# Expert-weight prefetch in the MoE stage: three spare landing areas, a new load order and slot arithmetic, and later gather steps

A Trainium2 kernel in raw Bass, reviewed for correctness before it was run.

## The reference

~~~python
import math
import jax, jax.numpy as jnp
from jax import lax
import numpy as np
D_MODEL = 1024
BATCH = 1
SEQ = 256
DEPTH = 1
EPS = 1e-5
NEG_INF = -1e30
A_HEADS = 8
A_HEAD_DIM = 64
A_WIDTH = A_HEADS * A_HEAD_DIM
A_PATTERNS = ((128, 1), (512, 4), (2048, 16))
A_QBLOCK = 64
B_HEADS = 8
B_NOPE = 64
B_ROPE = 32
B_V = 64
B_WIDTH = B_HEADS * B_V
Q_LORA = 256
KV_LORA = 128
ROPE_THETA = 10000.0
B_QBLOCK = 128
OFF_QA = 0
OFF_KA = OFF_QA + A_WIDTH
OFF_VA = OFF_KA + A_WIDTH
OFF_CQ = OFF_VA + A_WIDTH
OFF_CKV = OFF_CQ + Q_LORA
OFF_KR = OFF_CKV + KV_LORA
OFF_GA = OFF_KR + B_ROPE
OFF_GB = OFF_GA + D_MODEL
IN_COLS = OFF_GB + D_MODEL
N_EXPERTS = 32
TOP_K = 4
D_EXPERT = D_MODEL
SWIGLU_LIMIT = 7.0
SWIGLU_ALPHA = 1.702
MOE_BLOCK = 256
kernel_name = "hybrid_dilated_mla_moe_encoder"
def rmsnorm(x, g):
    xf = x.astype(jnp.float32)
    y = xf * lax.rsqrt(jnp.mean(xf * xf, axis=-1, keepdims=True) + EPS)
    return (y * g.astype(jnp.float32)).astype(x.dtype)
def alibi_slopes(n_heads):
    return 2.0 ** (-8.0 * (jnp.arange(n_heads, dtype=jnp.float32) + 1.0) / n_heads)
def dilated_pattern(q, k, v, window, dilation, slopes):
    B, S, H, Dh = q.shape
    hw = window // (2 * dilation)
    L = S // dilation
    nb = -(-L // A_QBLOCK)
    Lp = nb * A_QBLOCK
    W = A_QBLOCK + 2 * hw
    def strided(t):
        return t.reshape(B, L, dilation, H, Dh).transpose(0, 2, 1, 3, 4)
    qs = jnp.pad(strided(q), ((0, 0), (0, 0), (0, Lp - L), (0, 0), (0, 0)))
    kpad = ((0, 0), (0, 0), (hw, Lp - L + hw), (0, 0), (0, 0))
    ks = jnp.pad(strided(k), kpad)
    vs = jnp.pad(strided(v), kpad)
    qb = qs.reshape(B, dilation, nb, A_QBLOCK, H, Dh)
    kidx = jnp.arange(nb)[:, None] * A_QBLOCK + jnp.arange(W)[None, :]
    kb = ks[:, :, kidx]
    vb = vs[:, :, kidx]
    qpos = jnp.arange(nb)[:, None] * A_QBLOCK + jnp.arange(A_QBLOCK)[None, :]
    kpos = kidx - hw
    rel = kpos[:, None, :] - qpos[:, :, None]
    valid = (jnp.abs(rel) <= hw) & (kpos[:, None, :] >= 0) & (kpos[:, None, :] < L)
    dist = (jnp.abs(rel) * dilation).astype(jnp.float32)
    bias = -slopes[None, :, None, None] * dist[:, None, :, :]
    s = jnp.einsum('bdnqhe,bdnkhe->bdnhqk', qb, kb).astype(jnp.float32) * (A_HEAD_DIM ** -0.5)
    s = jnp.where(valid[:, None], s + bias, NEG_INF)
    m = jnp.max(s, axis=-1, keepdims=True)
    p = jnp.exp(s - m)
    l = jnp.sum(p, axis=-1)
    o = jnp.einsum('bdnhqk,bdnkhe->bdnqhe', (p / l[..., None]).astype(v.dtype), vb).astype(jnp.float32)
    lse = m[..., 0] + jnp.log(l)
    o = o.reshape(B, dilation, Lp, H, Dh)[:, :, :L].transpose(0, 2, 1, 3, 4).reshape(B, S, H, Dh)
    lse = lse.transpose(0, 1, 2, 4, 3).reshape(B, dilation, Lp, H)[:, :, :L]
    lse = lse.transpose(0, 2, 1, 3).reshape(B, S, H)
    return o, lse
def dilated_mixture(q, k, v):
    slopes = alibi_slopes(A_HEADS)
    outs, lses = [], []
    for window, dilation in A_PATTERNS:
        o, lse = dilated_pattern(q, k, v, window, dilation, slopes)
        outs.append(o)
        lses.append(lse)
    w = jax.nn.softmax(jnp.stack(lses, axis=0), axis=0)
    o = jnp.sum(w[..., None] * jnp.stack(outs, axis=0), axis=0)
    B, S = q.shape[0], q.shape[1]
    return o.reshape(B, S, A_WIDTH).astype(q.dtype)
def rope(x, cos, sin):
    xf = x.astype(jnp.float32)
    half = xf.shape[-1] // 2
    x1, x2 = xf[..., :half], xf[..., half:]
    return jnp.concatenate([x1 * cos - x2 * sin, x2 * cos + x1 * sin], axis=-1).astype(x.dtype)
def mla(c_q_raw, c_kv_raw, k_rope_raw, g_q, g_kv, w_uq, w_uk, w_uv):
    B, S, _ = c_q_raw.shape
    c_q = rmsnorm(c_q_raw, g_q)
    q = jnp.einsum('bsr,rhe->bshe', c_q, w_uq)
    q_nope, q_rope = q[..., :B_NOPE], q[..., B_NOPE:]
    c_kv = rmsnorm(c_kv_raw, g_kv)
    k_nope = jnp.einsum('bsr,rhe->bshe', c_kv, w_uk)
    v = jnp.einsum('bsr,rhe->bshe', c_kv, w_uv)
    pos = jnp.arange(S, dtype=jnp.float32)
    inv_freq = ROPE_THETA ** (-jnp.arange(0, B_ROPE, 2, dtype=jnp.float32) / B_ROPE)
    ang = pos[:, None] * inv_freq[None, :]
    cos, sin = jnp.cos(ang), jnp.sin(ang)
    q_rope = rope(q_rope, cos[None, :, None], sin[None, :, None])
    k_rope = rope(k_rope_raw, cos[None], sin[None])
    scale = (B_NOPE + B_ROPE) ** -0.5
    nb = S // B_QBLOCK
    qn = q_nope.reshape(B, nb, B_QBLOCK, B_HEADS, B_NOPE).transpose(1, 0, 2, 3, 4)
    qr = q_rope.reshape(B, nb, B_QBLOCK, B_HEADS, B_ROPE).transpose(1, 0, 2, 3, 4)
    def attend(blk):
        qn_b, qr_b = blk
        s = (jnp.einsum('bqhe,bkhe->bhqk', qn_b, k_nope)
             + jnp.einsum('bqhe,bke->bhqk', qr_b, k_rope)).astype(jnp.float32) * scale
        p = jax.nn.softmax(s, axis=-1)
        return jnp.einsum('bhqk,bkhe->bqhe', p.astype(v.dtype), v)
    o = lax.map(attend, (qn, qr))
    return o.transpose(1, 0, 2, 3, 4).reshape(B, S, B_WIDTH)
def moe(h, w_router, b_router, w_gu, b_gu, w_down, b_down):
    B, S, D = h.shape
    T = B * S
    xt = h.reshape(T, D)
    logits = (xt @ w_router + b_router).astype(jnp.float32)
    top_v, top_i = lax.top_k(logits, TOP_K)
    gates = jax.nn.softmax(top_v, axis=-1)
    N = T * TOP_K
    e_flat = top_i.reshape(N).astype(jnp.int32)
    tok_flat = (jnp.arange(N, dtype=jnp.int32) // TOP_K).astype(jnp.int32)
    g_flat = gates.reshape(N)
    order = jnp.argsort(e_flat)
    e_sorted = e_flat[order]
    counts = jnp.bincount(e_flat, length=N_EXPERTS).astype(jnp.int32)
    padded = (counts + MOE_BLOCK - 1) // MOE_BLOCK * MOE_BLOCK
    start = jnp.cumsum(counts) - counts
    pend = jnp.cumsum(padded)
    pstart = pend - padded
    rank = jnp.arange(N, dtype=jnp.int32) - start[e_sorted]
    dest = pstart[e_sorted] + rank
    NP = N + N_EXPERTS * MOE_BLOCK
    row_tok = jnp.full((NP,), T, dtype=jnp.int32).at[dest].set(tok_flat[order])
    row_w = jnp.zeros((NP,), jnp.float32).at[dest].set(g_flat[order])
    nblk = NP // MOE_BLOCK
    blk_start = jnp.arange(nblk, dtype=jnp.int32) * MOE_BLOCK
    blk_e = jnp.minimum(jnp.sum(pend[None, :] <= blk_start[:, None], axis=1), N_EXPERTS - 1).astype(jnp.int32)
    x_pad = jnp.concatenate([xt, jnp.zeros((1, D), xt.dtype)], axis=0)
    xb = x_pad[row_tok].reshape(nblk, MOE_BLOCK, D)
    def expert_block(args):
        xblk, e = args
        gu = xblk @ w_gu[e] + b_gu[e]
        gate = jnp.minimum(gu[:, :D_EXPERT], SWIGLU_LIMIT)
        up = jnp.clip(gu[:, D_EXPERT:], -SWIGLU_LIMIT, SWIGLU_LIMIT)
        act = (up + 1.0) * (gate * jax.nn.sigmoid(SWIGLU_ALPHA * gate))
        return act @ w_down[e] + b_down[e]
    yb = lax.map(expert_block, (xb, blk_e)).reshape(NP, D)
    out = jnp.zeros((T + 1, D), jnp.float32).at[row_tok].add(row_w[:, None] * yb.astype(jnp.float32))
    return out[:T].reshape(B, S, D).astype(h.dtype)
def setup_inputs(seed: int = 0) -> dict:
    key = jax.random.key(seed)
    ks = jax.random.split(key, 20)
    n = jax.random.normal
    f = jnp.float32
    return {
        "x": n(ks[0], (BATCH, SEQ, D_MODEL), f),
        "norm1_g": 1.0 + 0.02 * n(ks[1], (DEPTH, D_MODEL), f),
        "w_in": n(ks[2], (DEPTH, D_MODEL, IN_COLS), f) * D_MODEL ** -0.5,
        "q_a_norm_g": 1.0 + 0.02 * n(ks[3], (DEPTH, Q_LORA), f),
        "kv_a_norm_g": 1.0 + 0.02 * n(ks[4], (DEPTH, KV_LORA), f),
        "w_uq": n(ks[5], (DEPTH, Q_LORA, B_HEADS, B_NOPE + B_ROPE), f) * Q_LORA ** -0.5,
        "w_uk": n(ks[6], (DEPTH, KV_LORA, B_HEADS, B_NOPE), f) * KV_LORA ** -0.5,
        "w_uv": n(ks[7], (DEPTH, KV_LORA, B_HEADS, B_V), f) * KV_LORA ** -0.5,
        "w_a_out": n(ks[8], (DEPTH, A_WIDTH, D_MODEL), f) * A_WIDTH ** -0.5,
        "w_b_out": n(ks[9], (DEPTH, B_WIDTH, D_MODEL), f) * B_WIDTH ** -0.5,
        "w_o": n(ks[10], (DEPTH, D_MODEL, D_MODEL), f) * D_MODEL ** -0.5,
        "norm2_g": 1.0 + 0.02 * n(ks[11], (DEPTH, D_MODEL), f),
        "w_router": n(ks[12], (DEPTH, D_MODEL, N_EXPERTS), f) * D_MODEL ** -0.5,
        "b_router": 0.01 * n(ks[13], (DEPTH, N_EXPERTS), f),
        "w_gate_up": n(ks[14], (DEPTH, N_EXPERTS, D_MODEL, 2 * D_EXPERT), f) * D_MODEL ** -0.5,
        "b_gate_up": 0.02 * n(ks[15], (DEPTH, N_EXPERTS, 2 * D_EXPERT), f),
        "w_down": n(ks[16], (DEPTH, N_EXPERTS, D_EXPERT, D_MODEL), f) * D_EXPERT ** -0.5,
        "b_down": 0.02 * n(ks[17], (DEPTH, N_EXPERTS, D_MODEL), f),
        "final_g": 1.0 + 0.02 * n(ks[18], (D_MODEL,), f),
    }
def reference(x, norm1_g, w_in, q_a_norm_g, kv_a_norm_g, w_uq, w_uk, w_uv, w_a_out, w_b_out, w_o,
              norm2_g, w_router, b_router, w_gate_up, b_gate_up, w_down, b_down, final_g):
    B, S, D = x.shape
    for l in range(DEPTH):
        h = rmsnorm(x, norm1_g[l])
        z = h @ w_in[l]
        qa = z[..., OFF_QA:OFF_KA].reshape(B, S, A_HEADS, A_HEAD_DIM)
        ka = z[..., OFF_KA:OFF_VA].reshape(B, S, A_HEADS, A_HEAD_DIM)
        va = z[..., OFF_VA:OFF_CQ].reshape(B, S, A_HEADS, A_HEAD_DIM)
        o_a = dilated_mixture(qa, ka, va)
        o_b = mla(z[..., OFF_CQ:OFF_CKV], z[..., OFF_CKV:OFF_KR], z[..., OFF_KR:OFF_GA],
                  q_a_norm_g[l], kv_a_norm_g[l], w_uq[l], w_uk[l], w_uv[l])
        gate_a = jax.nn.sigmoid(z[..., OFF_GA:OFF_GB])
        gate_b = jax.nn.sigmoid(z[..., OFF_GB:IN_COLS])
        merged = gate_a * (o_a @ w_a_out[l]) + gate_b * (o_b @ w_b_out[l])
        x = x + merged @ w_o[l]
        h2 = rmsnorm(x, norm2_g[l])
        x = x + moe(h2, w_router[l], b_router[l], w_gate_up[l], b_gate_up[l], w_down[l], b_down[l])
    return rmsnorm(x, final_g)
_drawn_inputs = setup_inputs
def setup_inputs(seed=0):
    import zlib
    import numpy as np
    out = dict(_drawn_inputs(seed))
    spreads = {}
    factors = {'q_a_norm_g': 8.0,
     'kv_a_norm_g': 5.21,
     'b_gate_up': 5.153,
     'b_down': 24.136,
     'final_g': 24.584,
     'norm2_g': 3.252,
     'b_router': 4.075}
    for name, (base, spread) in spreads.items():
        noise = np.random.default_rng([zlib.crc32(name.encode()), seed]).standard_normal(out[name].shape)
        drawn = base * np.exp(spread * noise) if base else spread * noise
        out[name] = __import__('jax').numpy.asarray(drawn.astype(out[name].dtype))
    for name, factor in factors.items():
        out[name] = (out[name] * factor).astype(out[name].dtype)
    return out
~~~

## The kernel before

This version passed the check below.

Parts that the change does not touch are left out, as marked.

~~~python
import math
from contextlib import ExitStack
import numpy as np
import concourse.bass as bass
from concourse import mybir
F32 = mybir.dt.float32
I32 = mybir.dt.int32
ALU = mybir.AluOpType
ACT = mybir.ActivationFunctionType
AX_X = mybir.AxisListType.X
P = 128
D = 1024
SEQ = 256
TT = SEQ // P
KT = D // P
EPS = 1e-5
HEADS = 8
HD = 64
AW = HEADS * HD
NOPE, ROPE = 64, 32
QK_B = NOPE + ROPE
Q_RANK, KV_RANK = 256, 128
LATENT = Q_RANK + KV_RANK + ROPE
OFF_LATENT = 3 * AW
OFF_GATES = OFF_LATENT + LATENT
SCALE_A = HD ** -0.5
SCALE_B = QK_B ** -0.5
PATTERNS = ((128, 1), (512, 4), (2048, 16))
NEG = -1e30
BIG = 3e38
E = 32
TOP = 4
F = D
LIMIT, ALPHA = 7.0, 1.702
CAP = 64
ROUNDS = SEQ // CAP
BANK = 512
WARM_UP = 0
SLOT = 2048
RING = 16
FRONT = [("latent", 2), ("qk", 4), ("v", 2), ("uq", 1), ("uk", 1), ("uv", 1), ("gates", 8), ("out", 4), ("wo", 4)]
FIRST = {}
for _name, _n in FRONT:
    FIRST[_name] = sum(n for _, n in FRONT[:len(FIRST)])
N_FRONT = sum(n for _, n in FRONT)
UP_SLOTS = KT
DOWN_SLOTS = KT // 2
PER_EXPERT = UP_SLOTS + DOWN_SLOTS
SPARE = 2
UNROLL = RING // math.gcd(RING, PER_EXPERT)
TURNS = UNROLL * PER_EXPERT // RING
def constants():
    p = np.arange(P)
    ident = np.eye(P)
    inv = 10000.0 ** (-np.arange(0, ROPE, 2, dtype=np.float32) / ROPE)
    ang = np.arange(SEQ, dtype=np.float32)[:, None] * inv[None, :].astype(np.float32)
    cos, sin = np.cos(ang), np.sin(ang)
    rope_cos = np.concatenate([cos, cos], 1).reshape(TT, P, ROPE).transpose(1, 0, 2).reshape(P, -1)
    rope_sin = np.concatenate([sin, -sin], 1).reshape(TT, P, ROPE).transpose(1, 0, 2).reshape(P, -1)
    slot = np.arange(CAP)
    none = np.full(CAP, -5 * SEQ)
    slots = np.tile(np.concatenate([slot, none, none, slot]), (P, 1))
    before = (p[:, None] < p[None, :]).astype(np.float32)
    ones = np.ones((P, P))
    fold = np.tile(np.eye(E), (P // E, 1))
    delta = p[:, None] - (np.arange(SEQ + P)[None, :] - P)
    dist = np.abs(delta)
    count = sum(((delta % d == 0) & (dist <= w // 2)).astype(int) for w, d in PATTERNS)
    log_count = np.where(count > 0, np.log(np.maximum(count, 1)), NEG)
    parts = {"ident": ident, "cos": rope_cos, "sin": rope_sin, "slots": slots, "before": before,
             "ones": ones, "fold": fold, "dist": dist, "log_count": log_count}
    at, place = 0, {}
# ... lines 73 to 76 left out
def build(nc, x, norm1_g, w_in, q_a_norm_g, kv_a_norm_g, w_uq, w_uk, w_uv, w_a_out, w_b_out, w_o,
          norm2_g, w_router, b_router, w_gate_up, b_gate_up, w_down, b_down, final_g, table, out):
    place = constants()[1]
    table_width = sum(n for _, n in place.values())
    fixed_width = place["dist"][0]
    with ExitStack() as ctx:
        def sb(name, shape, dt=F32):
            return ctx.enter_context(nc.sbuf_tensor(name, shape, dt))
        def sem(name):
            return ctx.enter_context(nc.semaphore(name))
        ring = sb("ring", [P, RING, SLOT])
        xrow = sb("xrow", [P, TT, D])
        const = sb("const", [P, fixed_width])
        g1 = sb("g1", [P, KT])
# ... lines 91 to 124 left out
        kTb = view("a", 2048, HEADS, SEQ)
        qb = xrow[:, :, 0:HEADS * QK_B]
        kcat = view("g", 0, TT, HEADS, QK_B)
        cn = view("g", 1536, TT, Q_RANK + KV_RANK)
# ... lines 129 to 142 left out
        gate_c, up_c, sig, act_v = (view("g", 512 * n, BANK) for n in range(4))
        x_e = view("g", 2048, BANK)
        xT_e = view("g", 2560, 2, BANK)
        actT = view("g", 3584, BANK)
        gf = view("s", 0, D)
        y_e = view("s", 1024, BANK)
        pick = view("s", 1536, 2, TT, CAP)
        expert_row = view("s", 1792, 2, CAP)
        part_rows = view("s", 1920, TT, P)
        gated = view("o", 0, 2, TT, 4 * CAP)
        gatedT = view("o", 1024, 2, 4, P)
        bias_a = view("o", 1024, 2, SEQ + P)
        dist = arena["t"][:, 0:SEQ + P]
        log_count = arena["t"][:, SEQ + P:2 * (SEQ + P)]
        def cst(name):
            a, n = place[name]
            return const[:, a:a + n]
        ident = cst("ident")
        cos2 = cst("cos").rearrange("p (t n) -> p t n", t=TT)
        sin2 = cst("sin").rearrange("p (t n) -> p t n", t=TT)
        slots, before, ones, fold = (cst(n) for n in ("slots", "before", "ones", "fold"))
        spare = ((view("a", 3072, D), view("s", 0, D)), (xrow[:, 0, :], xrow[:, 1, :]))
        ps = ctx.enter_context(nc.psum_tensor("ps", [P, 8, BANK], F32))
        GATE, UP, Y, MIX = 4, 5, 6, 7
        s_g1, s_g2c = sem("g1_loaded"), sem("g2_col_loaded")
        s_x, s_ident, s_const, s_tab, s_small, s_mid = (sem("x_loaded0"), sem("x_loaded1")), sem("ident_loaded"), sem("const_loaded"), sem("table_loaded"), sem("small_loaded"), sem("mid_loaded")
        s_xagain = sem("x_again")
        s_bias, s_gf = sem("bias_loaded"), sem("final_g_loaded")
        spared, opened = (sem("spare_loaded0"), sem("spare_loaded1")), sem("sums_opened")
        loaded = [sem(f"slot_loaded{s}") for s in range(RING)]
        freed = sem("ring_freed")
        squares, power, ms = sem("squares"), sem("power"), sem("mean_squares")
        xs_ready, hT_ps, hT_v, hT_a = sem("xs_ready"), sem("hT_ps"), sem("hT_vector"), sem("hT_scalar")
        zeroed, cleared = sem("zeroed"), sem("cleared")
        lat_sq, cn_ready, kr_ready = sem("latent_squares"), sem("cn_ready"), sem("kr_ready")
        q_ready, k_ready = sem("q_ready"), sem("k_ready")
        cT_ps, cT_ready = sem("cT_ps"), sem("cT_ready")
        va_ready = sem("va_ready")
        uq_half, qb_ready, kvb_ready = sem("uq_half"), sem("qb_ready"), sem("kvb_ready")
        roped, pool_step = sem("roped"), sem("pool_step")
        biased = sem("scores_bias_ready")
        s_done, max_ready, dve_step = sem("scores_done"), sem("max_ready"), sem("dve_step")
        exp_done, probs_ready = sem("exp_done"), sem("probs_ready")
        pT_ps, pT_ready, pv_done, o_ready = sem("probsT_ps"), sem("probsT_ready"), sem("pv_done"), sem("o_ready")
        bT_ps, bq_ready, bk_ready = sem("bT_ps"), sem("bq_ready"), sem("bk_ready")
        gz_ready, gates_on = sem("gate_z_ready"), sem("gates_on")
        ab_done, merged = sem("ab_done"), sem("merged")
        wo_done = sem("wo_done")
        x2_ready, x2_sq, h2_ready = sem("x2_ready"), sem("x2_squares"), sem("h2_ready")
        x2T_ps, x2T_v, x2T_a = sem("x2T_ps"), sem("x2T_vector"), sem("x2T_scalar")
# ... lines 193 to 200 left out
        first_rows = sem("first_rows")
        clamped2, raised, scattered = sem("clamped_up"), sem("raised"), sem("scattered")
        v_loaded, v_pick, v_gathered, v_xe, v_xTd, v_xT, v_gTd, v_gT = (sem("over_" + n) for n in (
            "loaded", "pick", "gathered", "xe", "xT_done", "xT", "gatedT_done", "gatedT"))
        v_up, v_cl, v_sig, v_act, v_aTd, v_aT, v_yd, v_y = (sem("over_" + n) for n in (
            "up_done", "clamped", "sig", "act", "actT_done", "actT", "y_done", "y"))
        v_gate, v_cl2, v_raised = sem("over_gate_done"), sem("over_clamped_up"), sem("over_raised")
        fin_sq, fin_ready, s_out = sem("fin_squares"), sem("fin_ready"), sem("stored")
        x_rows = x[0].rearrange("(t p) d -> p t d", p=P)
        out_rows = out[0].rearrange("(t p) d -> p t d", p=P)
        win = w_in[0].rearrange("(k p) n -> p k n", p=P)
        up_rows = w_gate_up[0].rearrange("e (k p) n -> p (e k) n", p=P)
        down_rows = w_down[0].rearrange("e (k p) n -> p (e k) n", p=P)
        ab_rows = [w[0].rearrange("(k p) n -> p k n", p=P) for w in (w_a_out, w_b_out)]
        wo_rows = w_o[0].rearrange("(k p) n -> p k n", p=P)
        def slot(n, *shape):
            v = ring[:, n % RING, 0:int(np.prod(shape))]
            if len(shape) == 2:
                v = v.rearrange("p (a b) -> p a b", a=shape[0])
            return v
        def place_of(n, first):
            r = n if first and n < N_FRONT + RING else n - SPARE
            return r % RING, r // RING + 1
        def through(name):
            return FIRST[name] + dict(FRONT)[name]
        block = ctx.enter_context(nc.Block())
        @block.sync
        def _(sp):
            front = []
            for n in range(2):
                front.append((slot(n, 4, LATENT), win[:, 4 * n:4 * n + 4, OFF_LATENT:OFF_GATES]))
            for n in range(4):
                front.append((slot(FIRST["qk"] + n, 2, 2 * AW), win[:, 2 * n:2 * n + 2, 0:2 * AW]))
            for n in range(2):
                front.append((slot(FIRST["v"] + n, 4, AW), win[:, 4 * n:4 * n + 4, 2 * AW:3 * AW]))
            front.append((slot(FIRST["uq"], 2, HEADS * QK_B), w_uq[0].rearrange("(k p) h e -> p k (h e)", p=P)))
            front.append((slot(FIRST["uk"], HEADS * NOPE), w_uk[0].rearrange("p h e -> p (h e)")))
            front.append((slot(FIRST["uv"], HEADS * HD), w_uv[0].rearrange("p h e -> p (h e)")))
            for n in range(8):
                a = OFF_GATES + n * 2 * P
                front.append((slot(FIRST["gates"] + n, KT, 2 * P), win[:, :, a:a + 2 * P]))
            for half in range(2):
                for m in range(2):
                    front.append((slot(FIRST["out"] + 2 * half + m, 4, BANK),
                                  ab_rows[m][:, :, half * BANK:(half + 1) * BANK]))
            for n in range(4):
                front.append((slot(FIRST["wo"] + n, 2, D), wo_rows[:, 2 * n:2 * n + 2, :]))
            for t in range(TT):
                sp.dma_start(xrow[:, t:t + 1, :], x_rows[:, t:t + 1, :]).then_inc(s_x[t], 16)
            with nc.allow_non_contiguous_dma(reason="norm weights as columns, 1k words"):
                sp.dma_start(g1[:, :], norm1_g[0].rearrange("(k p) -> p k", p=P)).then_inc(s_g1, 16)
            for n, (dst, src) in enumerate(front):
                if n >= RING:
                    sp.wait_ge(freed, n - RING + 1)
                sp.dma_start(dst, src).then_inc(loaded[n % RING], 16)
            def expert_load(i, n, out_to=None):
                u, j = divmod(n - N_FRONT, PER_EXPERT)
                if j < UP_SLOTS:
                    src = up_rows[:, bass.ds(i * (UNROLL * KT) + (u * KT + j), 1), :]
                else:
                    src = down_rows[:, bass.ds(i * (UNROLL * KT) + (u * KT + 2 * (j - UP_SLOTS)), 2), :]
                if out_to is None:
                    at = place_of(n, isinstance(i, int))[0]
                    dst = ring[:, at:at + 1, :] if j < UP_SLOTS else slot(at, 2, D)
                    sp.dma_start(dst, src).then_inc(loaded[at], 16)
                else:
                    for part, dst in enumerate(out_to):
                        sp.dma_start(dst, src[:, 0, part * D:(part + 1) * D]).then_inc(spared[n % 2], 16)
            for n in range(N_FRONT, N_FRONT + UNROLL * PER_EXPERT):
                if n < N_FRONT + RING:
                    sp.wait_ge(freed, n - RING + 1)
                    expert_load(0, n)
                elif n < N_FRONT + RING + SPARE:
                    if n == N_FRONT + RING + 1:
                        sp.wait_ge(opened, 1)
                    expert_load(0, n, spare[n - N_FRONT - RING])
                else:
                    sp.wait_ge(freed, n - RING + 1 - (SPARE if n < N_FRONT + RING + SPARE + RING else 0))
                    expert_load(0, n)
            sp.wait_ge(freed, N_FRONT + RING + SPARE)
            sp.dma_start(gf[:, :], final_g.rearrange("(a d) -> a d", a=1).to_broadcast([P, D])).then_inc(s_gf, 16)
            with sp.Fori(1, E // UNROLL) as i:
                for n in range(N_FRONT, N_FRONT + UNROLL * PER_EXPERT):
                    sp.wait_ge(freed, i * (UNROLL * PER_EXPERT) + (n - RING + 1))
                    expert_load(i, n)
            sp.wait_ge(freed, N_FRONT + E * PER_EXPERT)
            sp.wait_ge(over_ready, 1)
            any_over = sp.value_load(over[0:1, ROUNDS * E:ROUNDS * E + 1])
            with sp.If(any_over > 0):
                done = sp.alloc_register("over_done_sp")
                sp.reg_mov(done, 0)
                with sp.Fori(1, ROUNDS) as r:
                    with sp.Fori(0, E) as e:
                        need = sp.value_load(over[0:1, bass.ds(r * E + e, 1)])
                        with sp.If(need > 0):
                            k = sp.snap(done)
                            row = sp.snap(e * KT)
                            sp.reg_add(done, done, 1)
                            sp.wait_ge(scattered, k + 1)
                            for j in range(UP_SLOTS):
                                sp.dma_start(ring[:, j:j + 1, :], up_rows[:, bass.ds(row + j, 1), :]).then_inc(v_loaded, 16)
# ... lines 302 to 307 left out
        def _(pool):
# ... lines 309 to 318 left out
            def turn(rows, a, b, heads):
                nonlocal steps
                half = ROPE // 2
                if heads:
                    c, s = (t.unsqueeze(2).to_broadcast([P, TT, HEADS, ROPE]) for t in (cos2, sin2))
                else:
                    c, s = cos2, sin2
                pool.tensor_tensor(a, rows, c, ALU.mult).then_inc(pool_step, 1)
# ... lines 327 to 341 left out
            for k in range(HEADS):
                if k >= 2:
                    pool.wait_ge(max_ready, k - 1)
                pool.tensor_scalar(bias_a[:, k % 2, :], dist, -2.0 ** (-8.0 * (k + 1) / HEADS), None, ALU.mult).then_inc(pool_step, 1)
                steps += 1
                pool.wait_ge(pool_step, steps)
                pool.tensor_tensor(bias_a[:, k % 2, :], bias_a[:, k % 2, :], log_count, ALU.add).then_inc(biased, 1)
            pool.wait_ge(qb_ready, 2)
            turn(qb.rearrange("p t (h e) -> p t h e", h=HEADS)[:, :, :, NOPE:QK_B], rope_a, rope_b, True).then_inc(roped, 1)
            pool.wait_ge(s_done, 2 * HEADS)
            pool.memset(up_bias, 0.0).then_inc(cleared, 1)
# ... lines 353 to 364 left out
        def _(act):
            act.dma_start(ident, table[:, 0:P]).then_inc(s_ident, 16)
            for t in range(TT):
                act.wait_ge(s_x[t], 16)
# ... lines 369 to 386 left out
            for t in range(TT):
                act.wait_ge(freed, through("latent"))
                act.activation(cn[:, t, 0:Q_RANK], ps[:, 4 + t, 0:Q_RANK], ACT.Square, accum_out=sums[:, 4 + t:5 + t])
                act.activation(cn[:, t, Q_RANK:], ps[:, 4 + t, Q_RANK:Q_RANK + KV_RANK], ACT.Square,
                               accum_out=sums[:, 6 + t:7 + t]).then_inc(lat_sq, 1)
            act.wait_ge(freed, through("qk"))
            act.wait_ge(hT_ps, 4)
            for j in range(2):
# ... lines 395 to 407 left out
            exps(1)
            act.wait_ge(freed, through("v"))
            for t in range(TT):
                last = act.activation(va[:, t, :], ps[:, 6 + t, :], ACT.Copy)
            last.then_inc(va_ready, 1)
            for p in range(HEADS // 2):
# ... lines 414 to 418 left out
                if p < 2:
                    act.wait_ge(*((uq_half, 1), (freed, through("uq")))[p])
                    act.activation(qb[:, p, 0:5 * QK_B], ps[:, 6, 0:5 * QK_B], ACT.Copy)
                    act.activation(qb[:, p, 5 * QK_B:], ps[:, 7, 0:3 * QK_B], ACT.Copy).then_inc(qb_ready, 1)
                else:
                    act.wait_ge(freed, through(("uk", "uv")[p - 2]))
                    for t in range(TT):
                        if p == 2:
# ... lines 427 to 434 left out
            act.wait_ge(bT_ps, HEADS)
            act.dma_start(xrow[:, :, :], x_rows).then_inc(s_xagain, 16)
            exps(HEADS)
            exps(HEADS + 1)
# ... lines 439 to 465 left out
            act.activation(warm[:, 1:2], eps[:, 0:1], ACT.Sigmoid)
            def take_mix(dst):
                return act.activation(dst, ps[:, MIX, :], ACT.Copy)
            act.wait_ge(gathered, 1)
# ... lines 470 to 474 left out
            with act.Fori(0, E // UNROLL) as i:
                for u in range(UNROLL):
# ... lines 477 to 484 left out
                    act.activation(sig, gate_c, ACT.Sigmoid, scale=ALPHA).then_inc(sig_ready, 1)
                    act.wait_ge(freed, i * (UNROLL * PER_EXPERT) + (N_FRONT + (u + 1) * PER_EXPERT))
                    act.activation(y_e, ps[:, Y, :], ACT.Copy).then_inc(y_ready, 1)
            act.wait_ge(over_ready, 1)
# ... lines 489 to 516 left out
            for m in range(2 * TT):
                t, a = m // 2, m % 2 * BANK
                act.wait_ge(fin_ready, m + 1)
                act.dma_start(out_rows[:, t:t + 1, a:a + BANK], xrow[:, t:t + 1, a:a + BANK]).then_inc(s_out, 16)
            act.wait_ge(s_out, 16 * 2 * TT)
        @block.vector
        def _(dve):
# ... lines 524 to 529 left out
            for t in range(TT):
# ... lines 531 to 537 left out
                dve.wait_ge(power, t + 1)
                dve.tensor_scalar(xs[:, t, :], xrow[:, t, :], sums[:, 2 + t:3 + t], None, ALU.mult).then_inc(xs_ready, 1)
            dve.wait_ge(s_g1, 16)
            for j in (0, 1):
# ... lines 542 to 554 left out
            last.then_inc(cn_ready, 1)
            dve.wait_ge(freed, through("qk"))
            dve.wait_ge(cleared, 1)
            for j in range(2):
# ... lines 559 to 564 left out
            dve.tensor_tensor(cT[:, 0:2, :], ps[:, 4, :].rearrange("p (a b) -> p a b", a=2),
                              gq[:, :].unsqueeze(2).to_broadcast([P, 2, SEQ]), ALU.mult)
            dve.tensor_scalar(cT[:, 2, :], ps[:, 5, 0:SEQ], gkv[:, 0:1], None, ALU.mult).then_inc(cT_ready, 1)
            def maxes(k):
                dve.wait_ge(s_done, k + 1)
# ... lines 570 to 578 left out
                step_wait()
                dve.tensor_scalar(soft[:, b, 0:2], soft[:, b, 6:8], -1.0 if k < HEADS else -SCALE_B, None, ALU.mult).then_inc(max_ready, 1)
            def norms(k):
                b = k % 2
# ... lines 583 to 591 left out
            def take_gates(g):
                dve.wait_ge(freed, FIRST["gates"] + g + 1)
                dve.tensor_copy(gateT[:, 2 * g:2 * g + 2, :], ps[:, 6 + g % 2, :].rearrange("p (a b) -> p a b", a=2)).then_inc(gz_ready, 1)
            for p in range(HEADS // 2):
# ... lines 596 to 634 left out
            def residual(t, n):
                dve.wait_ge(*((wo_done, 1), (wo_done, 1), (wo_done, 2), (freed, through("wo")))[2 * t + n])
                dve.tensor_tensor(xrow[:, t, n * BANK:(n + 1) * BANK], xrow[:, t, n * BANK:(n + 1) * BANK], ps[:, 4 + 2 * t + n, :],
                                  ALU.add).then_inc(x2_ready, 1)
# ... lines 639 to 644 left out
            def choose(t):
# ... lines 646 to 654 left out
                stepped(dve.tensor_copy(strike[:, t, 0:TOP], best[:, t, 0:TOP]))
                dve.tensor_scalar(sums[:, 12 + t:13 + t], best[:, t, 0:1], -1.0, None, ALU.mult).then_inc(top_ready, 1)
                step_wait()
                stepped(dve.match_replace(struck[:, t, :], strike[:, t, :], logits[:, t, :], -BIG))
                step_wait()
                dve.tensor_scalar(chosen[:, t, :], struck[:, t, 0:E], -BIG, None, ALU.is_equal).then_inc(chosen_ready, 1)
            def normed(t, n):
                a = n * BANK
# ... lines 663 to 709 left out
            step_wait()
            dve.tensor_scalar(over[0:1, ROUNDS * E:ROUNDS * E + 1], sums[0:1, 14:15], float(CAP), None, ALU.is_gt).then_inc(over_ready, 1)
            dve.wait_ge(expo_ready, 1)
            stepped(dve.tensor_tensor(expo[:, :, :], expo[:, :, :], chosen[:, :, :], ALU.mult))
# ... lines 714 to 730 left out
            with dve.Fori(0, E // UNROLL) as i:
                for u in range(UNROLL):
                    e = i * UNROLL + u
                    dve.wait_ge(up_done, e + 1)
                    clamp_up().then_inc(clamped2, 1)
                    dve.wait_ge(freed, i * (UNROLL * PER_EXPERT) + (N_FRONT + u * PER_EXPERT + UP_SLOTS))
                    clamp_gate().then_inc(clamped, 1)
                    dve.wait_ge(clamped, e + 1)
# ... lines 739 to 773 left out
                            dve.reg_add(done, done, 1)
                        dve.nop()
                dve.nop()
            def last_norm(t, n):
                dve.wait_ge(power, 6 + t)
                dve.scalar_tensor_tensor(out=xrow[:, t, n * BANK:(n + 1) * BANK], in0=ps[:, 2 * t + n, :], scalar=sums[:, 2 + t:3 + t],
                                         in1=gf[:, n * BANK:(n + 1) * BANK], op0=ALU.mult, op1=ALU.mult).then_inc(fin_ready, 1)
            dve.wait_ge(s_gf, 16)
            dve.wait_ge(fin_sq, 2)
            mean_square(0).then_inc(ms, 1)
            last_norm(0, 0)
            last_norm(0, 1)
            dve.wait_ge(fin_sq, 4)
            mean_square(1).then_inc(ms, 1)
            last_norm(1, 0)
            last_norm(1, 1)
        @block.tensor
        def _(pe):
            def arrived(n):
                pe.wait_ge(loaded[n % RING], 16 * (n // RING + 1))
            pe.wait_ge(s_ident, 16)
            for n in range(WARM_UP):
                pe.matmul(ps[:, 7, 0:P], ident, ident, start=True, stop=True)
            for t in range(TT):
                pe.wait_ge(xs_ready, t + 1)
                for k in range(KT):
                    last = pe.transpose(ps[:, k // 2, k % 2 * SEQ + t * P:k % 2 * SEQ + (t + 1) * P], xs[:, t, k * P:(k + 1) * P], ident)
                    if t == TT - 1 and k % 2:
                        last.then_inc(hT_ps, 1)
            for k in range(KT):
                if k % 2 == 0:
                    pe.wait_ge((hT_v, hT_a)[k // 4], k // 2 % 2 + 1)
                if k % 4 == 0:
                    arrived(FIRST["latent"] + k // 4)
                w = slot(FIRST["latent"] + k // 4, 4, LATENT)
                for t in range(TT):
                    last = pe.matmul(ps[:, 4 + t, 0:LATENT], hT[:, k, t * P:(t + 1) * P], w[:, k % 4, :], start=k == 0, stop=k == KT - 1)
                if k == 3:
                    last.then_inc(freed, 1)
            last.then_inc(freed, 1)
            for k in range(KT):
                if k % 2 == 0:
                    arrived(FIRST["qk"] + k // 2)
                w = slot(FIRST["qk"] + k // 2, 2, 2 * AW)
                for c in range(8):
                    last = pe.matmul(ps[:, c // 2, c % 2 * SEQ:(c % 2 + 1) * SEQ], w[:, k % 2, c * P:(c + 1) * P], hT[:, k, :],
                                     start=k == 0 and c % 2 == 0, stop=k == KT - 1, skip_group_check=True)
                if k % 2:
                    last.then_inc(freed, 1)
            pe.wait_ge(cn_ready, 1)
            for c in range(3):
                for t in range(TT):
                    b, a = (4, c * SEQ) if c < 2 else (5, 0)
                    last = pe.transpose(ps[:, b, a + t * P:a + (t + 1) * P], cn[:, t, c * P:(c + 1) * P], ident)
            last.then_inc(cT_ps, 1)
            def scores(k):
                for t in range(TT):
                    if k < HEADS:
                        q, key = qmT[:, k, t * P:(t + 1) * P], kT[:, k // 2, :]
                    else:
                        q, key = qTb[0:QK_B, k - HEADS, t * P:(t + 1) * P], kTb[0:QK_B, k - HEADS, :]
                    last = pe.matmul(ps[:, k % 2, t * SEQ:(t + 1) * SEQ], q, key, start=True, stop=True)
                last.then_inc(s_done, 1)
            def turn_probs(k):
# ... lines 838 to 855 left out
            for k in range(KT):
# ... lines 857 to 866 left out
                if k % 4 == 3:
                    last.then_inc(freed, 1)
            def latent_part(n):
                name = ("uq", "uq", "uk", "uv")[n]
                arrived(FIRST[name])
                pe.wait_ge(*((va_ready, 1), (qb_ready, 1), (qb_ready, 2), (kvb_ready, 1))[n])
                if n < 2:
                    w = slot(FIRST[name], 2, HEADS * QK_B)
                    for b, (a, z) in enumerate(((0, 5 * QK_B), (5 * QK_B, HEADS * QK_B))):
                        for c in range(2):
                            last = pe.matmul(ps[:, 6 + b, 0:z - a], cT[:, c, n * P:(n + 1) * P], w[:, c, a:z], start=c == 0, stop=c == 1)
                    last.then_inc((uq_half, freed)[n], 1)
                    return
                for t in range(TT):
                    last = pe.matmul(ps[:, 6 + t, :], cT[:, 2, t * P:(t + 1) * P], slot(FIRST[name], AW), start=True, stop=True)
                last.then_inc(freed, 1)
            for p in range(HEADS // 2):
                for k in (2 * p, 2 * p + 1):
# ... lines 885 to 905 left out
            def gates(g):
# ... lines 907 to 911 left out
                for c in range(2):
                    for k in range(KT):
                        last = pe.matmul(ps[:, 6 + g % 2, c * SEQ:(c + 1) * SEQ], w[:, k, c * P:(c + 1) * P], hT[:, k, :], start=k == 0, stop=k == KT - 1)
                last.then_inc(freed, 1)
            pe.wait_ge(bq_ready, 1)
            pe.wait_ge(bk_ready, 1)
# ... lines 918 to 940 left out
            mix_out(2, 0)
            mix_out(3, 0).then_inc(freed, 1)
            pe.wait_ge(o_ready, HEADS)
            arrived(FIRST["out"] + 1)
# ... lines 945 to 948 left out
            for d in range(4, KT):
                pe.wait_ge(merged, d - 3)
                last = mix_out(d, 0)
                if d in (4, 7):
                    last.then_inc(freed, 1)
                mix_out(d, 1).then_inc(ab_done, 1)
            def turn_rows(t, j):
# ... lines 956 to 967 left out
            def add_parts(t):
                pe.wait_ge(part_ready, t + 1)
                pe.matmul(ps[:, 5, t * E:(t + 1) * E], part_rows[:, t, :], fold, start=True, stop=True).then_inc(logit_done, 1)
            def open_sums(t, n):
                return pe.matmul(ps[:, 2 * t + n, :], ident, xrow[:, t, n * BANK:(n + 1) * BANK], start=True, stop=False, skip_group_check=True)
# ... lines 973 to 976 left out
            for k in range(KT):
# ... lines 978 to 982 left out
                if k == 0:
                    last.then_inc(freed, 1)
            last.then_inc(wo_done, 1)
            pe.wait_ge(router_ready, 1)
# ... lines 987 to 997 left out
            for k in range(KT):
                last = project(1, k, 1)
                if k % 2:
                    last.then_inc(freed, 1)
                if k == 3:
                    turn_rows(1, 0)
# ... lines 1004 to 1015 left out
            pe.matmul(counts[:, E:2 * E], before, chosen[:, 1, :], start=False, stop=True, skip_group_check=True)
            pe.matmul(counts[:, 2 * E:3 * E], ones, chosen[:, 1, :], start=False, stop=True, skip_group_check=True).then_inc(count_done, 1)
            open_sums(1, 0)
            def gather(b, first=False):
                for t in range(TT):
                    if first:
# ... lines 1022 to 1030 left out
            def turn_gated(b, bank=MIX):
                for n in range(2):
                    for t in range(TT):
                        last = pe.transpose(ps[:, bank, (2 * n + t) * P:(2 * n + t + 1) * P], gated[:, b, t, n * P:(n + 1) * P], ident)
                return last
            def lhs(rows, k):
# ... lines 1037 to 1040 left out
            def up_tile(b, k, w, up_sem):
                for bank in (UP, GATE):
                    for n in range(2):
                        last = pe.matmul(ps[n * CAP:(n + 1) * CAP, bank, :], lhs(xT_e[:, b], k), w[bank - GATE][:, n * BANK:(n + 1) * BANK],
                                         start=k == 0, stop=k == KT - 1, skip_group_check=True)
                    if bank == UP and k == KT - 1:
                        last.then_inc(up_sem, 1)
                return last
            def up_biases(b):
                for bank in (GATE, UP):
                    for n in range(2):
                        a = (bank - GATE) * F + n * BANK
                        pe.matmul(ps[n * CAP:(n + 1) * CAP, bank, :], expert_row[:, b, :], up_bias[:, a:a + BANK],
                                         start=False, stop=False, skip_group_check=True)
            def down_tile(k, w):
                for n in range(2):
                    last = pe.matmul(ps[n * CAP:(n + 1) * CAP, Y, :], lhs(actT, k), w[:, n * BANK:(n + 1) * BANK],
                                     start=k == 0, stop=k == KT - 1, skip_group_check=True)
                return last
            def scatter(b, n):
                t, half = divmod(n, 2)
                return pe.matmul(ps[:, n, :], gatedT[:, b, 2 * half + t, :], y_e, start=False, stop=False, skip_group_check=True)
            pe.wait_ge(pick_ready, 1)
            gather(0, first=True).then_inc(gathered, 1)
            open_sums(1, 1).then_inc(opened, 1)
            pe.wait_ge(xe_ready, 1)
            turn(x_e).then_inc(xT_done, 1)
            pe.wait_ge(first_gates, 1)
            turn_gated(1, Y).then_inc(first_ps, 1)
            pe.wait_ge(over_ready, 1)
            pe.wait_ge(down_bias_in, 32)
            pe.wait_ge(xT_ready, 1)
            def experts(i):
                for u in range(UNROLL):
                    e = i * UNROLL + u
                    b = u % 2
                    def use(j):
                        n = N_FRONT + u * PER_EXPERT + j
                        if isinstance(i, int) and 0 <= n - N_FRONT - RING < SPARE:
                            pe.wait_ge(spared[n % 2], 32)
                            return spare[n - N_FRONT - RING]
                        at, count = place_of(n, isinstance(i, int))
                        pe.wait_ge(loaded[at], i * (16 * TURNS) + 16 * count)
                        return halves(at)
                    for k in range(KT):
                        up_tile(b, k, use(k), up_done).then_inc(freed, 1)
                        if k == 0:
                            pe.wait_ge(pick_ready, e + 2)
                            gather(1 - b).then_inc(gathered, 1)
                        if k == 2:
                            pe.wait_ge(xe_ready, e + 2)
                            turn(x_e).then_inc(xT_done, 1)
                        if k == 5:
                            pe.wait_ge(xT_ready, e + 2)
                            pe.wait_ge(gated_ready, e + 1)
                            turn_gated(b).then_inc(gT_done, 1)
                        if k == 6:
                            up_biases(b)
                    pe.wait_ge(y_ready, e + 1)
                    for n in range(3):
                        scatter(1 - b, n)
                    pe.wait_ge(gT_ready, e + 1)
                    pe.wait_ge(act_ready, e + 1)
                    turn(act_v).then_inc(actT_done, 1)
                    scatter(1 - b, 3)
                    pe.wait_ge(actT_ready, e + 1)
                    for j in range(DOWN_SLOTS):
                        w = use(UP_SLOTS + j)
                        down_tile(2 * j, w[0])
                        last = down_tile(2 * j + 1, w[1])
                        last.then_inc(freed, 1)
            experts(0)
            with pe.Fori(1, E // UNROLL) as i:
                experts(i)
            pe.wait_ge(y_ready, E + 1)
# ... lines 1116 to 1121 left out
            with pe.If(any_over > 0):
                done = pe.alloc_register("over_done_pe")
                pe.reg_mov(done, 0)
                with pe.Fori(1, ROUNDS) as r:
                    with pe.Fori(0, E) as e:
                        need = pe.value_load(over[0:1, bass.ds(r * E + e, 1)])
                        with pe.If(need > 0):
# ... lines 1129 to 1134 left out
                            turn_gated(0).then_inc(v_gTd, 1)
                            pe.wait_ge(v_loaded, k * (16 * PER_EXPERT) + 16 * PER_EXPERT)
                            for j in range(KT):
                                last = up_tile(0, j, halves(j), v_up)
# ... lines 1139 to 1156 left out
INPUTS = ["x", "norm1_g", "w_in", "q_a_norm_g", "kv_a_norm_g", "w_uq", "w_uk", "w_uv", "w_a_out", "w_b_out", "w_o",
          "norm2_g", "w_router", "b_router", "w_gate_up", "b_gate_up", "w_down", "b_down", "final_g"]
def kernel(**inputs):
# ... lines 1160 to 1163 left out
    for name in INPUTS:
        a = np.ascontiguousarray(inputs[name])
        arrays[f"in_{name}"] = a
        args.append(nc.dram_tensor(f"in_{name}", a.shape, mybir.dt.from_np(a.dtype), kind="ExternalInput").ap())
    table = constants()[0]
    arrays["in_table"] = table
    args.append(nc.dram_tensor("in_table", table.shape, F32, kind="ExternalInput").ap())
    out = nc.dram_tensor("out", (1, SEQ, D), F32, kind="ExternalOutput").ap()
# ... lines 1172 to 1174 left out
~~~

## The change

The change brings more of the first experts' weights on chip before the expert loop starts. Tiles 7, 17 and 18 of the expert stream land in SBUF that is idle at that point (arena `g`, then `a`/`s`, then `xrow`). Every other tile stays in the 16-slot ring, with its slot and the wait on the slot's last user computed by `place_of` and `last_in_slot`. Tiles that need no `wo` slot, and spare tile 17, are issued ahead of the rest. The gather and the transpose of the next expert's rows each move one k step later, and the unused warm-up matmuls are removed.

~~~diff
--- before.py
+++ after.py
@@ -34,9 +34,8 @@
 LIMIT, ALPHA = 7.0, 1.702
 CAP = 64
 ROUNDS = SEQ // CAP
 BANK = 512
-WARM_UP = 0
 SLOT = 2048
 RING = 16
 FRONT = [("latent", 2), ("qk", 4), ("v", 2), ("uq", 1), ("uk", 1), ("uv", 1), ("gates", 8), ("out", 4), ("wo", 4)]
 FIRST = {}
@@ -45,9 +44,9 @@
 N_FRONT = sum(n for _, n in FRONT)
 UP_SLOTS = KT
 DOWN_SLOTS = KT // 2
 PER_EXPERT = UP_SLOTS + DOWN_SLOTS
-SPARE = 2
+SPARE = (KT - 1, RING + 1, RING + 2)
 UNROLL = RING // math.gcd(RING, PER_EXPERT)
 TURNS = UNROLL * PER_EXPERT // RING
 def constants():
     p = np.arange(P)
@@ -160,16 +159,16 @@
         ident = cst("ident")
         cos2 = cst("cos").rearrange("p (t n) -> p t n", t=TT)
         sin2 = cst("sin").rearrange("p (t n) -> p t n", t=TT)
         slots, before, ones, fold = (cst(n) for n in ("slots", "before", "ones", "fold"))
-        spare = ((view("a", 3072, D), view("s", 0, D)), (xrow[:, 0, :], xrow[:, 1, :]))
+        spare = ((view("g", 0, D), view("g", D, D)), (view("a", 3072, D), view("s", 0, D)), (xrow[:, 0, :], xrow[:, 1, :]))
         ps = ctx.enter_context(nc.psum_tensor("ps", [P, 8, BANK], F32))
         GATE, UP, Y, MIX = 4, 5, 6, 7
         s_g1, s_g2c = sem("g1_loaded"), sem("g2_col_loaded")
         s_x, s_ident, s_const, s_tab, s_small, s_mid = (sem("x_loaded0"), sem("x_loaded1")), sem("ident_loaded"), sem("const_loaded"), sem("table_loaded"), sem("small_loaded"), sem("mid_loaded")
         s_xagain = sem("x_again")
         s_bias, s_gf = sem("bias_loaded"), sem("final_g_loaded")
-        spared, opened = (sem("spare_loaded0"), sem("spare_loaded1")), sem("sums_opened")
+        spared, opened = [sem(f"spare_loaded{n}") for n in range(len(SPARE))], sem("sums_opened")
         loaded = [sem(f"slot_loaded{s}") for s in range(RING)]
         freed = sem("ring_freed")
         squares, power, ms = sem("squares"), sem("power"), sem("mean_squares")
         xs_ready, hT_ps, hT_v, hT_a = sem("xs_ready"), sem("hT_ps"), sem("hT_vector"), sem("hT_scalar")
@@ -218,10 +217,13 @@
             if len(shape) == 2:
                 v = v.rearrange("p (a b) -> p a b", a=shape[0])
             return v
         def place_of(n, first):
-            r = n if first and n < N_FRONT + RING else n - SPARE
+            r = n - sum(N_FRONT + m < n or not first for m in SPARE)
             return r % RING, r // RING + 1
+        def last_in_slot(n):
+            r = n - sum(N_FRONT + m < n for m in SPARE) - RING
+            return next(m for m in range(n) if m - sum(N_FRONT + x < m for x in SPARE) == r and m - N_FRONT not in SPARE)
         def through(name):
             return FIRST[name] + dict(FRONT)[name]
         block = ctx.enter_context(nc.Block())
         @block.sync
@@ -252,33 +254,36 @@
             for n, (dst, src) in enumerate(front):
                 if n >= RING:
                     sp.wait_ge(freed, n - RING + 1)
                 sp.dma_start(dst, src).then_inc(loaded[n % RING], 16)
-            def expert_load(i, n, out_to=None):
+            def expert_load(i, n, which=None):
                 u, j = divmod(n - N_FRONT, PER_EXPERT)
                 if j < UP_SLOTS:
                     src = up_rows[:, bass.ds(i * (UNROLL * KT) + (u * KT + j), 1), :]
                 else:
                     src = down_rows[:, bass.ds(i * (UNROLL * KT) + (u * KT + 2 * (j - UP_SLOTS)), 2), :]
-                if out_to is None:
+                if which is None:
                     at = place_of(n, isinstance(i, int))[0]
                     dst = ring[:, at:at + 1, :] if j < UP_SLOTS else slot(at, 2, D)
                     sp.dma_start(dst, src).then_inc(loaded[at], 16)
                 else:
-                    for part, dst in enumerate(out_to):
-                        sp.dma_start(dst, src[:, 0, part * D:(part + 1) * D]).then_inc(spared[n % 2], 16)
-            for n in range(N_FRONT, N_FRONT + UNROLL * PER_EXPERT):
-                if n < N_FRONT + RING:
-                    sp.wait_ge(freed, n - RING + 1)
+                    for part, dst in enumerate(spare[which]):
+                        sp.dma_start(dst, src[:, 0, part * D:(part + 1) * D]).then_inc(spared[which], 16)
+            before_wo = [m for m in range(RING + 1 - dict(FRONT)["wo"]) if m not in SPARE] + [SPARE[1]]
+            filling = [m for m in range(RING + 1) if m not in SPARE and m not in before_wo] + [SPARE[0], SPARE[2]]
+            for m in before_wo + filling + list(range(RING + 3, UNROLL * PER_EXPERT)):
+                n = N_FRONT + m
+                if m in SPARE:
+                    which = SPARE.index(m)
+                    if which == 0:
+                        sp.wait_ge(freed, through("wo"))
+                    if which == 2:
+                        sp.wait_ge(opened, 1)
+                    expert_load(0, n, which)
+                else:
+                    sp.wait_ge(freed, last_in_slot(n) + 1)
                     expert_load(0, n)
-                elif n < N_FRONT + RING + SPARE:
-                    if n == N_FRONT + RING + 1:
-                        sp.wait_ge(opened, 1)
-                    expert_load(0, n, spare[n - N_FRONT - RING])
-                else:
-                    sp.wait_ge(freed, n - RING + 1 - (SPARE if n < N_FRONT + RING + SPARE + RING else 0))
-                    expert_load(0, n)
-            sp.wait_ge(freed, N_FRONT + RING + SPARE)
+            sp.wait_ge(freed, N_FRONT + SPARE[2] + 1)
             sp.dma_start(gf[:, :], final_g.rearrange("(a d) -> a d", a=1).to_broadcast([P, D])).then_inc(s_gf, 16)
             with sp.Fori(1, E // UNROLL) as i:
                 for n in range(N_FRONT, N_FRONT + UNROLL * PER_EXPERT):
                     sp.wait_ge(freed, i * (UNROLL * PER_EXPERT) + (n - RING + 1))
@@ -791,10 +796,8 @@
         def _(pe):
             def arrived(n):
                 pe.wait_ge(loaded[n % RING], 16 * (n // RING + 1))
             pe.wait_ge(s_ident, 16)
-            for n in range(WARM_UP):
-                pe.matmul(ps[:, 7, 0:P], ident, ident, start=True, stop=True)
             for t in range(TT):
                 pe.wait_ge(xs_ready, t + 1)
                 for k in range(KT):
                     last = pe.transpose(ps[:, k // 2, k % 2 * SEQ + t * P:k % 2 * SEQ + (t + 1) * P], xs[:, t, k * P:(k + 1) * P], ident)
@@ -1075,20 +1078,21 @@
                     e = i * UNROLL + u
                     b = u % 2
                     def use(j):
                         n = N_FRONT + u * PER_EXPERT + j
-                        if isinstance(i, int) and 0 <= n - N_FRONT - RING < SPARE:
-                            pe.wait_ge(spared[n % 2], 32)
-                            return spare[n - N_FRONT - RING]
+                        if isinstance(i, int) and n - N_FRONT in SPARE:
+                            which = SPARE.index(n - N_FRONT)
+                            pe.wait_ge(spared[which], 32)
+                            return spare[which]
                         at, count = place_of(n, isinstance(i, int))
                         pe.wait_ge(loaded[at], i * (16 * TURNS) + 16 * count)
                         return halves(at)
                     for k in range(KT):
                         up_tile(b, k, use(k), up_done).then_inc(freed, 1)
-                        if k == 0:
+                        if k == 1:
                             pe.wait_ge(pick_ready, e + 2)
                             gather(1 - b).then_inc(gathered, 1)
-                        if k == 2:
+                        if k == 3:
                             pe.wait_ge(xe_ready, e + 2)
                             turn(x_e).then_inc(xT_done, 1)
                         if k == 5:
                             pe.wait_ge(xT_ready, e + 2)
~~~

## The check

The check is the build for the chip, then a run in the instruction-level simulator with its race detector on. The run must end, and the outputs must be finite and agree with the reference within bounds. The ways it can end:

A. it passes
B. a data race: two accesses to the same memory (SBUF, PSUM or DRAM) that nothing orders, a PSUM bank conflict among them
C. a semaphore race: a wait that different increments can meet, or an increment or clear that is not ordered with a wait and can change what the wait sees
D. deadlock or hang: instructions wait on each other for ever, whether the build finds the cycle, the simulator stops, or the run times out
E. NaN or inf turns up in an output or on the way
F. wrong values: finite, but they differ from the reference by more than the check allows
G. a read of memory that was never written or still holds another tile's data, or an access out of bounds
H. the build refuses the kernel: no space, an operand or instruction that the hardware rules do not allow, or a check of the builder such as low-precision accumulation
I. the chip stops the program with an error

## The review, before the run

Numbers: `N_FRONT` = 27, `PER_EXPERT` = 12, `RING` = 16, `UNROLL` = 4, `TURNS` = 3, `SPARE` = (7, 17, 18).

**Ring slots, safe.** In the first pass `place_of` gives r = 27..33 for tiles 0..6 and 34..42 for tiles 8..16. Tile 19 (n = 46) gets r = 43, so the ring sequence has no hole. In the loop r = n - 3. For i = 1, n = 27 this is slot 8 with count 2 + 3 = 5, and global r = 72 also gives slot 8, count 5.

**Waits on `freed`, safe.** `last_in_slot` gives `freed` >= 12 for tile 0, 19 for tile 8, 23 for tile 12, 27 for tile 16 and 28 for tile 19. Tile 26 has target r = 34; the search skips spare n = 34, finds n = 35 and waits for 36. Tile 35 has target 43; it skips n = 44 and 45 and finds 46. The loop's `n - RING + 1` still holds, since every tile there is three ring places behind its number.

**Deadlock, not found.** Tile 7 waits only for `freed` >= 27. Tile 18 waits for `opened`, which PE raises before `experts(0)`. Nothing PE needs earlier is queued behind that wait. Moving the gather to `k == 1` and the turn to `k == 3` keeps their order ahead of `k == 5`.

**Spare semaphores, safe.** Each spare has its own semaphore, two DMAs of 16 and a wait for 32. `gf` reuses `s` 0..1023 after `freed` >= 46, and tile 17 is released at 45.

**Spare 1, uncertain.** Tile 17 now goes to `a` 3072..4095 and `s` 0..1023 at about `freed` >= 23; before, the load into these words came after `freed` >= 27. The `wo` products are still running then. Whether merged rows or other data live there is in the omitted view definitions.

**Spare 0, least trust.** `(view("g", 0, D), view("g", D, D))` covers `g` 0..2047. `gate_c, up_c, sig, act_v = (view("g", 512 * n, BANK) for n in range(4))` covers exactly the same words:
- `gate_c` 0..511
- `up_c` 512..1023
- `sig` 1024..1535
- `act_v` 1536..2047

Tile 7 is the k = 7 up tile of expert 0. `up_tile` runs `for bank in (UP, GATE)` and picks `w[bank - GATE]`. UP therefore reads `g` 1024..2047 first, and GATE then reads `g` 0..1023. The n = 1 matmul of GATE reads 512..1023, which is `up_c`.

The release for the up half comes in between: `if bank == UP and k == KT - 1: last.then_inc(up_sem, 1)`. On the other side the vector engine runs `dve.wait_ge(up_done, e + 1)` and `clamp_up().then_inc(clamped2, 1)`, before its wait on `freed`. The body of `clamp_up` is omitted, but `up_c` is by its name and use the clamped up half.

At e = 0, then, VectorE may write `up_c` as soon as the UP matmuls finish, while PE still has two GATE matmuls to run on that tile. Nothing orders the last GATE read before that write. As the Trainium skill's architecture overview says, the engines run in parallel and only semaphores order them.

Before the change tile 7 was in the ring, so an early `up_done` was harmless. The other three overlaps are closed:
- `clamp_gate` waits for `freed` >= `N_FRONT` + 8, after the GATE matmuls.
- `sig` follows the clamped gate.
- `act_v` comes later still.

The collision happens once, at expert 0. It could also spoil the gate columns of the second half, but a race detector reports the unordered pair first.

**Shapes, dtypes, numerics.** The spare tuple indexes like `halves(at)`. All three spare tiles have j < 8 (7, 5, 6), so `src[:, 0, part * D:(part + 1) * D]` fits. The arithmetic is unchanged. One more semaphore is unlikely to exceed the supply.

A 7%, B 84%, C 1%, D 2%, E 1%, F 3%, G 1%, H 1%, I 0%.

Forecast: B.

## The result

The version failed with a data race.

~~~text
RaceCondition: Single-core race (core 0)
WRITE(area_g) without proper synchronization with prior op READ(area_g) which is PE instruction #617, but this WRITE is only synchronized with PE instructions through #615.
Prior Instruction I-2581 :  PE Matmult out=[dt.float32@ps_set+264192:[[4096, 64], [1, 512]]] in=[dt.float32@area_g_set+512:[[4160, 128], [1, 512]], dt.float32@area_g_set+3008:[[4160, 128], [1, 64]]] start_tensor_calc=False stop_tensor_calc=True tile_size=(128, 64) tile_position=(0, 64)  update:S[ring_freed]++1
Current Instruction I-1548 : DVE TensorScalarPtr wait:S[up_done]>=R[DVE_tmp_1545] out=[dt.float32@area_g_set+512:[[4160, 128], [1, 512]]] in=[dt.float32@ps_set+2560:[[4096, 128], [1, 512]], 7, -7] op0=AluOpType.min reverse0=False op1=AluOpType.max reverse1=False apply_transpose=False is_tensor_scalar_addr=False is_scalar_tensor_tensor=False is_tensor_tensor_scan=False negate_second_output=False  update:S[clamped_up]++1
~~~

## The repair

A later version passed the same check. Against the failing version:

~~~diff
--- before.py
+++ after.py
@@ -39,19 +39,19 @@
 RING = 16
 FRONT = [("latent", 2), ("qk", 4), ("v", 2), ("uq", 1), ("uk", 1), ("uv", 1), ("gates", 8), ("out", 4), ("wo", 4)]
 FIRST = {}
 for _name, _n in FRONT:
     FIRST[_name] = sum(n for _, n in FRONT[:len(FIRST)])
 N_FRONT = sum(n for _, n in FRONT)
 UP_SLOTS = KT
 DOWN_SLOTS = KT // 2
 PER_EXPERT = UP_SLOTS + DOWN_SLOTS
-SPARE = (KT - 1, RING + 1, RING + 2)
+SPARE = (KT - 2, RING + 1, RING + 2)
 UNROLL = RING // math.gcd(RING, PER_EXPERT)
 TURNS = UNROLL * PER_EXPERT // RING
 def constants():
     p = np.arange(P)
     ident = np.eye(P)
     inv = 10000.0 ** (-np.arange(0, ROPE, 2, dtype=np.float32) / ROPE)
     ang = np.arange(SEQ, dtype=np.float32)[:, None] * inv[None, :].astype(np.float32)
     cos, sin = np.cos(ang), np.sin(ang)
     rope_cos = np.concatenate([cos, cos], 1).reshape(TT, P, ROPE).transpose(1, 0, 2).reshape(P, -1)
~~~

## Why

**The fault.** `spare` gives the first landing area as `(view("g", 0, D), view("g", D, D))`, which is words 0..2047 of `area_g`. The expert scratch uses the same words: `gate_c, up_c, sig, act_v = (view("g", 512 * n, BANK) for n in range(4))`. So `up_c` is 512..1023. With `SPARE = (KT - 1, RING + 1, RING + 2)` the first entry is 7, so tile 7, the k = 7 up tile of expert 0, lands there.

`up_tile` runs `for bank in (UP, GATE)`. At k = 7 it issues four matmuls: UP n = 0, UP n = 1, GATE n = 0, GATE n = 1. The increment `if bank == UP and k == KT - 1: last.then_inc(up_sem, 1)` sits on the second of them. `w[bank - GATE]` makes GATE read the first half of the tile, and GATE n = 1 reads words 512..1023.

VectorE runs `dve.wait_ge(up_done, e + 1)` and then `clamp_up()`. Its wait on `freed` comes only afterwards. It may therefore write `up_c` after the second matmul, while the fourth still has to read those words.

**Match with the tool.** Each item agrees:
- The prior read is a PE matmul with an operand at `area_g_set+512`, 512 words long.
- Its other operand is at 3008 = 2560 + 7 · 64, which is `xT_e`, b = 0, k = 7.
- Its output offset is 264192 = 64 · 4096 + 4 · 512, that is partition 64 of bank 4. This is `GATE` with n = 1.
- The write reads `ps_set+2560`, which is bank 5 (`UP`), clamps to 7 and -7, waits on `up_done` and writes `area_g_set+512`.
- The write is ordered through #615. Two back from #617 in the loop order is UP n = 1, the carrier of `up_done`.

A spare is used only where `i` is an int, and tile 7 belongs to u = 0. The read is therefore in expert 0, whose `up_done` threshold is 1.

**The repair.** It changes one line: `SPARE = (KT - 2, RING + 1, RING + 2)`. Tile 6 now sits in `g` 0..2047, and tile 7 goes back to the ring at r = 33. All four k = 6 matmuls come before the k = 7 UP matmuls in PE order. The increment of `up_done` therefore follows every read of the spare, and the wait in front of `clamp_up` now covers them. The later writers of `gate_c`, `sig` and `act_v` follow as well. This is a cure: the missing order now exists, and no check was switched off.

`place_of`, `last_in_slot` and the issue lists derive from `SPARE`, so they follow without an edit. The repaired version keeps the early load of tile 17, the gather at `k == 1`, the turn at `k == 3`, the per-spare semaphores and the removed warm-up, and it passes. None of these caused the failure.

**Not settled.** No run shows whether the failing version would also have given wrong values. Moving the loop's wait on `freed` in front of `clamp_up` would also order the pair, at the price of an earlier stall for VectorE (not run).

## On a chip

It could do harm: VectorE may overwrite `g` 512..1023 while the last GATE matmul of expert 0 still reads weights there, which would give wrong gate columns 512..1023 for that expert. This rests on the code and on the Trainium skill's architecture overview, which has the engines run in parallel and calls unsynchronised access to the same memory a real hazard. Whether the timing would let the write overtake the read on a chip was not run.

## The review in hindsight

The review was right, and named the buffer, the words and the two instructions that the tool reported, and the trip that follows from them. The deciding step was to lay the spare's words over the scratch views and then to ask which PE instruction carries the increment that VectorE waits for: "The release for the up half comes in between". It then separated the four overlaps by their own waits. Three are ordered behind the full tile, because `clamp_gate` waits for `freed` >= `N_FRONT` + 8, and only `up_c` is released early.

It took the target of `clamp_up` from the name `up_c`, and said so; the tool's output address of 512 bears that out. Its doubt about spare 1 did not come true: the repaired version keeps that early load and passes.

## What to carry to other kernels

When a load is moved into memory that is idle "until later", list every later writer of those words and find the exact instruction whose increment lets that writer go. Of its own engine's instructions, a semaphore raised part-way through a step orders at most those that come before it in that engine's stream, so reads later in the same step need an order of their own. A release that was harmlessly early for one buffer can become a race when another buffer takes over those bytes.
